# A change to a kernel

A Trainium2 kernel in Tile. Each change is traced through the code before it is run; then its result is given, and at the end why.

## The inputs

From the reference program:

~~~python
D_MODEL = 2048
BATCH = 1
SEQ = 256
DEPTH = 1
RET_HEADS = 8
RET_QK_DIM = 128
RET_V_DIM = 256
RET_CHUNK = 128
RET_ROPE_BASE = 10000.0
SWA_Q_HEADS = 32
SWA_KV_HEADS = 8
SWA_HEAD_DIM = 64
SWA_WINDOW = 128
SWA_BLOCK = 128
D_FF = 5632
NORM_EPS = 1e-6
NEG_INF = -1e30
RET_QK_W = RET_HEADS * RET_QK_DIM
RET_V_W = RET_HEADS * RET_V_DIM
SWA_Q_W = SWA_Q_HEADS * SWA_HEAD_DIM
SWA_KV_W = SWA_KV_HEADS * SWA_HEAD_DIM
IN_SIZES = [RET_QK_W, RET_QK_W, RET_V_W, RET_V_W, SWA_Q_W, SWA_KV_W, SWA_KV_W, D_MODEL, D_MODEL]
IN_WIDTH = sum(IN_SIZES)
IN_SPLITS = [int(v) for v in np.cumsum(IN_SIZES)[:-1]]
N_MOD = 9
kernel_name = 'hybrid_retention_swa_macaron_adaln'
_drawn_inputs = setup_inputs
def setup_inputs(seed: int = 0) -> dict:
    key = jax.random.key(seed)
    ks = jax.random.split(key, 18)
    f32 = jnp.float32
    D = D_MODEL
    def nrm(k, shape, scale):
        return jax.random.normal(k, shape, f32) * scale
    return {
        'x': nrm(ks[0], (BATCH, SEQ, D), 1.0),
        'c': nrm(ks[1], (BATCH, D), 1.0),
        'w_ada': nrm(ks[2], (DEPTH, D, N_MOD * D), 0.5 * D ** -0.5),
        'b_ada': nrm(ks[3], (DEPTH, N_MOD * D), 0.01),
        'norm_ffn1': 1.0 + nrm(ks[4], (DEPTH, D), 0.02),
        'w_ffn1_gu': nrm(ks[5], (DEPTH, D, 2 * D_FF), D ** -0.5),
        'w_ffn1_down': nrm(ks[6], (DEPTH, D_FF, D), D_FF ** -0.5),
        'norm_mix': 1.0 + nrm(ks[7], (DEPTH, D), 0.02),
        'w_in': nrm(ks[8], (DEPTH, D, IN_WIDTH), D ** -0.5),
        'w_ret_branch': nrm(ks[9], (DEPTH, RET_V_W, D), RET_V_W ** -0.5),
        'w_swa_branch': nrm(ks[10], (DEPTH, SWA_Q_W, D), SWA_Q_W ** -0.5),
        'w_out': nrm(ks[11], (DEPTH, D, D), D ** -0.5),
        'sinks': nrm(ks[12], (DEPTH, SWA_Q_HEADS), 1.0),
        'norm_ffn2': 1.0 + nrm(ks[13], (DEPTH, D), 0.02),
        'w_ffn2_gu': nrm(ks[14], (DEPTH, D, 2 * D_FF), D ** -0.5),
        'w_ffn2_down': nrm(ks[15], (DEPTH, D_FF, D), D_FF ** -0.5),
        'norm_final': 1.0 + nrm(ks[16], (D,), 0.02),
    }
def setup_inputs(seed=0):
    import zlib
    import numpy as np
    out = dict(_drawn_inputs(seed))
    spreads = {}
    factors = {'b_ada': 6.85,
     'norm_ffn1': 8.0,
     'norm_mix': 8.0,
     'sinks': 64.0,
     'norm_ffn2': 21.86,
     'norm_final': 8.57}
    for name, (base, spread) in spreads.items():
        noise = np.random.default_rng([zlib.crc32(name.encode()), seed]).standard_normal(out[name].shape)
        drawn = base * np.exp(spread * noise) if base else spread * noise
        out[name] = __import__('jax').numpy.asarray(drawn.astype(out[name].dtype))
    for name, factor in factors.items():
        out[name] = (out[name] * factor).astype(out[name].dtype)
    return out
~~~

## The kernel

This version passes the check below. Parts that the changes do not touch are left out, as marked.

~~~python
from contextlib import ExitStack
import numpy as np
import concourse.bass as bass
import concourse.tile as tile
from concourse import mybir
from concourse._compat import with_exitstack
F32 = mybir.dt.float32
F32R = mybir.dt.float32r
U16 = mybir.dt.uint16
AF = mybir.ActivationFunctionType
ALU = mybir.AluOpType
AX = mybir.AxisListType
PSUM = bass.MemoryType.PSUM
P = 128
S = 256
D = 2048
DFF = 5632
NT = S // P
KD = D // P
KF = DFF // P
CH = 512
KB = 4
EPS = 1e-6
RAWS = 4
EARLY = 8
RH, RDK, RDV = 8, 128, 256
QH, KVH, HD = 32, 8, 64
O_RQ, O_RK, O_RV, O_RG = 0, 1024, 2048, 4096
O_SQ, O_SK, O_SV, O_GR, O_GS = 6144, 8192, 8704, 9216, 11264
C_ID = 0
C_COS = C_ID + P
C_SIN = C_COS + NT * 64
C_MASK = C_SIN + NT * 64
C_DEC = C_MASK + 3 * P
C_END = C_DEC + RH * 2 * P
# ... lines 36 to 44 left out
    before = np.where(i[None, :] > i[:, None], 0.0, -1e30).astype(f)
    lg = np.log(1.0 - 2.0 ** (-5.0 - np.arange(RH, dtype=np.float64)))
    dq = i[None, :] - i[:, None]
    dec = np.zeros((P, RH, 2, P))
# ... lines 49 to 89 left out
):
# ... lines 91 to 93 left out
    one = ctx.enter_context(tc.tile_pool(name="one", bufs=1))
    raws = ctx.enter_context(tc.tile_pool(name="raws", bufs=RAWS))
    wsp = ctx.enter_context(tc.tile_pool(name="wsp", bufs=3))
    asp = ctx.enter_context(tc.tile_pool(name="asp", bufs=2))
    slots = ctx.enter_context(tc.tile_pool(name="slots", bufs=4))
    tmp = ctx.enter_context(tc.tile_pool(name="tmp", bufs=5))
    flat = ctx.enter_context(tc.tile_pool(name="flat", bufs=3))
    back = ctx.enter_context(tc.tile_pool(name="back", bufs=4))
    two = ctx.enter_context(tc.tile_pool(name="two", bufs=2))
    psa = ctx.enter_context(tc.tile_pool(name="psa", bufs=4, space=PSUM))
    psm = ctx.enter_context(tc.tile_pool(name="psm", bufs=2, space=PSUM))
    psd = ctx.enter_context(tc.tile_pool(name="psd", bufs=2, space=PSUM))
    uid = [0]
    def nm(s):
        uid[0] += 1
        return f"{s}_{uid[0]}"
    def acc_bank():
        return psa.tile([P, CH], F32, tag="acc", name=nm("pa"))
    def bank():
        return psm.tile([P, CH], F32, tag="ps", name=nm("ps"))
    def side_bank():
        return psd.tile([P, CH], F32, tag="pd", name=nm("pd"))
    def t512():
        return tmp.tile([P, CH], F32, tag="t512", name=nm("t"))
    def a512():
        return t512()
    def slot():
        return slots.tile([P, KD * S], F32, tag="slot", name=nm("slot"))
    def small(n, tag):
        return two.tile([P, n], F32, tag=tag, name=nm(tag))
    small_c = one.tile([P, C_DEC], F32, tag="small_c", name="small_c")
    ident = small_c[:, C_ID : C_ID + P]
    c_row = one.tile([P, D], F32, tag="row", name="c_row")[0:1, :]
# ... lines 127 to 129 left out
    def small_loads():
        nc.sync.dma_start(ident, consts[:, C_ID : C_ID + P])
        for i, src in enumerate((norm_ffn1, norm_mix, norm_ffn2)):
            nc.sync.dma_start(
                rows[i * KD : (i + 1) * KD, :P], src[0].rearrange("(k p) -> k p", p=P)
            )
        nc.sync.dma_start(rows[:, P : 2 * P], b_rows[:P])
        nc.sync.dma_start(rows[: 9 * KD - P, 2 * P : 3 * P], b_rows[P:])
    x_sb = one.tile([P, NT, D], F32, tag="x", name="x_sb")
    eps = one.tile([P, 1], F32, tag="eps", name="eps")
# ... lines 140 to 142 left out
    sink_b = one.tile([P, QH], F32, tag="sink", name="sink_b")
    cact = one.tile([P, D], F32, tag="cact", name="cact")
# ... lines 145 to 148 left out
    gains = one.tile([P, 3, KD], F32, tag="gains", name="gains")
    bcols = one.tile([P, 9, KD], F32, tag="bcols", name="bcols")
# ... lines 151 to 163 left out
    modc = one.tile([P, 9, KD], F32, tag="modc", name="modc")
    AQ = 4
    def ada_load(m, k, w, loads=1):
        src = w_ada[(m * KD + k) * P : (m * KD + k + 1) * P, :]
        for i in range(loads):
            at = slice(i * D // loads, (i + 1) * D // loads)
            nc.sync.dma_start(w[:, at], src[:, at])
    def ada_pass(k, w, sums, q, passes=AQ):
        at = slice(q * D // passes, (q + 1) * D // passes)
        nc.vector.tensor_tensor_reduce(
            out=w[:, at],
            in0=w[:, at],
            in1=cact[:, at],
            scale=1.0,
            scalar=0.0,
            op0=ALU.mult,
            op1=ALU.add,
            accum_out=sums[:, k, q : q + 1],
        )
    def ada_sums():
        return two.tile([P, KD, AQ], F32, tag="sums", name=nm("sums"))
    def ada_end(m, ks, sums, i=None, passes=AQ):
        dest = modc[:, m, ks]
        nc.vector.tensor_reduce(out=dest, in_=sums[:, ks, :passes], axis=AX.X, op=ALU.add)
        nc.vector.tensor_add(dest, dest, bcols[:, m, ks])
        if i is not None:
            nc.vector.tensor_mul(dest, dest, gains[:, i, ks])
    def raw_row():
        raw = raws.tile([P, KB, CH], F32, tag="raw", name=nm("raw"))
        return raw.rearrange("p k n -> p (k n)")
    def two_rows():
        both = slot()
        turn = [both[:, :D], both[:, D:]]
        def place():
            turn.append(turn.pop(0))
            return turn[-1]
        return place
    def conditioning(outputs, place, behind):
        tiles = [(m, k) for m, _, _ in outputs for k in range(KD)]
        held = {}
        step = 0
        for m, gain, row in outputs:
            sums = ada_sums()
            for k in range(KD):
                for q in range(AQ):
# ... lines 209 to 222 left out
                    yield
    def gate_out(m, row):
        ps = bank()
        nc.tensor.transpose(ps[:KD, :P], modc[:, m, :], ident)
        flat = t512()[:KD, :P]
        nc.scalar.mul(flat, ps[:KD, :P], row)
        nc.gpsimd.dma_start(gate_d[m // 3].rearrange("(k p) -> k p", p=P), flat)
    def gate_row():
        return one.tile([P, D], F32, tag="row", name=nm("row"))
    gate_d = [tc.dram_tile([D], F32, name=f"gate_d{i}") for i in range(3)]
    def gate_load(row, m):
        return nc.gpsimd.dma_start(row, gate_d[m // 3][None, :].broadcast_to([P, D]))
    pace = {"steps": iter(()), "rate": 0.0, "due": 0.0, "behind": None}
    def set_pace(outputs, halves, place, ahead):
        assert next(pace["steps"], None) is None
        pace["steps"] = conditioning(outputs, place, pace["behind"])
        pace["rate"] = len(outputs) * KD * AQ / halves
        pace["due"] = 0.0
        pace["ahead"] = ahead
    def tick():
        pace["due"] += pace["rate"]
        while pace["due"] >= 1.0:
            pace["due"] -= 1.0
            next(pace["steps"], None)
    turns = []
    def turn_step():
        for one_turn in list(turns):
            if next(one_turn, turns) is turns:
                turns.remove(one_turn)
    def soon(one_turn):
        next(one_turn)
        turns.append(one_turn)
    side = []
    def step():
        while side:
            try:
                next(side[0])
                break
            except StopIteration:
                side.pop(0)
    def load(w, kb, c0):
        raw = raws.tile([P, KB, CH], F32, tag="raw", name=nm("raw"))
        nc.sync.dma_start(
            raw,
            w[kb * KB * P : (kb + 1) * KB * P, c0 : c0 + CH].rearrange(
                "(k p) n -> p k n", p=P
            ),
        )
        return raw
    def products(banks, ah, al, wh, wl, starts, ends, halves=range(NT)):
        n = ah.shape[1]
        for j in range(n):
            first, last = starts and j == 0, ends and j == n - 1
            for t in halves:
                ts = slice(t * P, (t + 1) * P)
                ps = banks[t]
                nc.tensor.matmul(ps, ah[:, j, ts], wh[:, j, :], start=first, stop=False)
                nc.tensor.matmul(ps, al[:, j, ts], wh[:, j, :], start=False, stop=False)
                nc.tensor.matmul(ps, ah[:, j, ts], wl[:, j, :], start=False, stop=last)
    def split(pool, tag, src, n, hi_engine="act"):
        k = src.shape[1]
        hi = pool.tile([P, 2, n], F32R, tag=tag + "h", name=nm(tag + "h"))[:, :k, :]
        lo = pool.tile([P, 2, n], F32R, tag=tag + "l", name=nm(tag + "l"))[:, :k, :]
        cast.append(nc.scalar.copy(hi, src).ins)
        del cast[:-1]
        nc.vector.tensor_sub(lo, src, hi.bitcast(F32))
        return hi, lo
    cast = []
    def pair_tile():
        return asp.tile([P, 2, CH], F32, tag="a", name=nm("a"))
    class Held:
        def __init__(self):
            self.hi = one.tile([P, KD, S], F32R, tag="hh", name=nm("hh"))
            self.lo = one.tile([P, KD, S], F32R, tag="hl", name=nm("hl"))
        def pair(self, k2):
            return self.hi[:, 2 * k2 : 2 * k2 + 2, :], self.lo[:, 2 * k2 : 2 * k2 + 2, :]
    class Whole:
        def __init__(self, tiles):
            self.tiles = tiles
        def pair(self, k2, home=None):
            t = self.tiles[k2 * 2 // KD]
            j = (2 * k2) % KD
            v = t.rearrange("p (k s) -> p k s", s=S)[:, j : j + 2, :]
            if home is None:
                both = pair_tile()
                home = [both[:, i].bitcast(F32R) for i in range(2)]
            hi, lo = (one_half.rearrange("p (k s) -> p k s", k=2) for one_half in home)
            nc.scalar.copy(hi, v)
            nc.vector.tensor_sub(lo, v, hi.bitcast(F32))
            return hi, lo
    def gemm_part(act, w, col0s, banks, kb, KT, ahead=None):
        pairs = [act.pair(kb * 2 + h) for h in range(2)]
# ... lines 315 to 327 left out
    def gemm(act, w, col0s, KT=KD, ahead=None):
        banks = [[acc_bank() for _ in range(NT)] for _ in col0s]
        for kb in range(KT // KB):
            gemm_part(act, w, col0s, banks, kb, KT, None if kb else ahead)
            step()
        return banks
    def home_tile():
        return slots.tile([P, 2, KD * P], F32R, tag="slot", name=nm("home"))
    def views_of(home):
        return [home[:, i].rearrange("p (k n) -> p k n", n=CH) for i in range(2)]
    def home_views():
        return views_of(home_tile())
    def at_first_use(make):
        made = []
        def get():
            if not made:
                made.append(make())
            return made[0]
        return get
    def weight(w, kb, c0, home=None):
        raw = load(w, kb, c0)
        def part(h):
            src = raw[:, 2 * h : 2 * h + 2, :]
            if home is None:
                return split(wsp, "w", src, CH)
            hi, lo = (home[i][:, 2 * h : 2 * h + 2, :] for i in range(2))
            nc.scalar.copy(hi, src)
            nc.vector.tensor_sub(lo, src, hi.bitcast(F32))
            return hi, lo
        return part
    def weight_by_parts(w, kb, c0, home=None):
        raw = load(w, kb, c0)
        made = {}
        def high(h):
            if home is None:
                made[h] = [
                    wsp.tile([P, 2, CH], F32R, tag=tag, name=nm(tag)) for tag in ("wh", "wl")
                ]
            else:
                views = home()
                made[h] = [view[:, 2 * h : 2 * h + 2, :] for view in views]
            nc.scalar.copy(made[h][0], raw[:, 2 * h : 2 * h + 2, :])
        def low(h):
            hi, lo = made[h]
            pace["behind"] = nc.vector.tensor_sub(
                lo, raw[:, 2 * h : 2 * h + 2, :], hi.bitcast(F32)
            )
        return high, low, made
    def transpose_to(dest, src_of, n, ps=None):
        ps = ps or bank()
        for j in range(n):
            nc.tensor.transpose(ps[:, j * P : (j + 1) * P], src_of(j), ident)
        nc.any.tensor_copy(dest, ps[:, : n * P])
    def words(t):
        return t.bitcast(U16).rearrange("p (n i) -> p n i", i=2)
    def turn_by_dma(dest, src, pool=flat, tag="flat"):
        held = {}
        def apart():
            planes = pool.tile([P, CH], F32, tag=tag, name=nm("flat"))
            planes = planes.bitcast(U16).rearrange("p (i n) -> p i n", i=2)
            with tc.issue_after(cast[-1]):
                for i in range(2):
                    nc.scalar.copy(planes[:, i, :], words(src)[:, :, i])
            held["planes"] = planes
        def turn():
            turned = back.tile([P, 2, KB, P], U16, tag="back", name=nm("back"))
            nc.sync.dma_start_transpose(
                turned.rearrange("p i k n -> p (i k) n"),
                held["planes"].rearrange("p i n -> p (i n)"),
            )
            held["turned"] = turned
        into = dest.bitcast(U16).rearrange("p k (s i) -> p k s i", i=2)
        def together():
            with tc.issue_after(cast[-1]):
                for i in range(2):
                    nc.scalar.copy(into[:, :, :, i], held["turned"][:, i])
        return apart, turn, together
    def rsqrt(v, n):
        r = small(n, f"rs{n}")
        q = small(n, f"rq{n}")
        nc.scalar.activation(r, v, AF.Sqrt)
        nc.vector.reciprocal(r, r)
        nc.vector.tensor_mul(q, r, r)
        nc.vector.tensor_mul(q, q, v)
        nc.vector.tensor_scalar(
            out=q, in0=q, scalar1=-0.5, scalar2=1.5, op0=ALU.mult, op1=ALU.add
        )
        nc.vector.tensor_mul(r, r, q)
        return r
    def flat_tile():
        return flat.tile([P, CH], F32, tag="flat", name=nm("flat"))
    def square_sum(dest, src, unread=side_bank):
        nc.scalar.activation(unread(), src, AF.Square, accum_out=dest)
    def root_table():
        nc.scalar.activation(small(1, "root"), eps, AF.Abs_reciprocal_sqrt)
    def mean_of_three(ssq, t):
        b = small(1, "base")
        nc.vector.tensor_reduce(
            out=b, in_=ssq[:, t * 4 : t * 4 + 3], axis=AX.X, op=ALU.add
        )
        nc.vector.tensor_scalar(
            out=b, in0=b, scalar1=1.0 / D, scalar2=EPS, op0=ALU.mult, op1=ALU.add
        )
        return b
    HALF = -0.5
    class Root:
        def __init__(self, ssq, t):
            self.base = mean_of_three(ssq, t)
            self.last = ssq[:, t * 4 + 3 : t * 4 + 4]
            self.r, self.v, self.q = (small(1, tag) for tag in ("rs1", "var", "rq1"))
        def root(self):
            nc.scalar.activation(
                self.r, self.last, AF.Abs_reciprocal_sqrt, bias=self.base, scale=1.0 / D
            )
        def mean(self):
            nc.vector.tensor_scalar(
                out=self.v, in0=self.last, scalar1=1.0 / D, scalar2=self.base,
                op0=ALU.mult, op1=ALU.add,
            )
        def near(self):
            nc.vector.scalar_tensor_tensor(
                out=self.q, in0=self.v, scalar=self.r, in1=self.r, op0=ALU.mult, op1=ALU.mult
            )
        def nearer(self):
            nc.vector.scalar_tensor_tensor(
                out=self.r, in0=self.q, scalar=-3.0, in1=self.r, op0=ALU.add, op1=ALU.mult
            )
        def all(self):
            for piece in (self.root, self.mean, self.near, self.nearer):
                piece()
            return self.r
    def modulated(held, k, src, m_shift, act=False):
        h = t512()[:, :S]
        scale = modc[:, m_shift + 1, k : k + 1]
        shift = modc[:, m_shift, k : k + 1]
        if act:
            nc.scalar.activation(h, src, AF.Identity, bias=shift, scale=scale)
        else:
            nc.vector.tensor_scalar(
                out=h, in0=src, scalar1=scale, scalar2=shift, op0=ALU.mult, op1=ALU.add
            )
        nc.scalar.copy(held.hi[:, k, :], h)
        nc.vector.tensor_sub(held.lo[:, k, :], h, held.hi[:, k, :].bitcast(F32))
    def add_gated(bank, t, c0, gate, ssq):
        y = t512()
        xs = x_sb[:, t, c0 : c0 + CH]
        nc.vector.tensor_mul(y, bank, gate[:, c0 : c0 + CH])
        nc.vector.tensor_add(xs, xs, y)
        ci = c0 // CH
        square_sum(ssq[:, t * 4 + ci : t * 4 + ci + 1], xs)
    def later(work, then=None, quick=False):
        (a0, t0, m0), (a1, t1, m1) = work
        order = [a0, a1, None, None, None, t0, t1, None, m0]
        for f in order[:7] + order[7 + quick :]:
            yield
            if f is not None:
                f()
        m1()
        if then is not None:
            then()
    def later_by_pairs(work):
        for apart, _, _ in work:
            apart()
        for _ in range(5):
            yield
        for a in range(0, len(work), 2):
            for which in (1, 2):
                yield
                for parts in work[a : a + 2]:
                    parts[which]()
    def later_by_three(work):
        (a0, t0, m0), (a1, t1, m1), (a2, t2, m2), (a3, t3, m3) = work
        yield
        for fs in (
            (a0,), (a1,), (a2,), (), (t0, t1), (t2,), (a3,), (m0,), (m1,), (m2,), (), (t3,),
            (), (m3,),
        ):
            for f in fs:
                f()
            yield
    def later_at_once(work):
        for which, steps in enumerate((4, 1, 0)):
            for parts in work:
                parts[which]()
            for _ in range(steps):
                yield
    def swiglu_up(banks_g, banks_u, tiles, ci, parts=None, by_dma=False):
        k0 = ci * KB
        dest = tiles[k0 // KD].rearrange("p (k s) -> p k s", s=S)
        kk = k0 % KD
        work = []
# ... lines 519 to 535 left out
        if work:
            turns.append(later(work))
    def ffn_up(held, w, tiles, first, bg=None, turned=(), ahead=None):
        for ci in range(first, DFF // CH):
            bg = bg or gemm(held, w, [ci * CH])[0]
            bu = gemm(held, w, [DFF + ci * CH], ahead=ahead)[0]
            swiglu_up(bg, bu, tiles, ci, by_dma=ci in turned)
            bg = ahead = None
    ORDERED = {mybir.EngineType.PE, mybir.EngineType.DVE, mybir.EngineType.Activation}
    def spare_of(held):
        return [
            t[:, KD // 2 :, :].rearrange("p (k a) s -> p k (a s)", a=2)
            for t in (held.hi, held.lo)
        ]
    def down_product(act, w, gate, KT, spare, before, after):
# ... lines 551 to 560 left out
        with tc.manual_schedule(engines=ORDERED):
# ... lines 562 to 564 left out
            def place(kb, h):
                if kb >= a:
                    halves = home[:, (kb - a) * 2 + h].rearrange("p (i n) -> p i n", i=2)
                    return [halves[:, i] for i in range(2)]
                if kb == a - 1:
                    return None
                return [back.tile([P, CH], F32R, tag="back", name=nm("back")) for _ in range(2)]
# ... lines 572 to 585 left out
            def last(t, which):
                for kb, h, (wh, wl) in which:
                    products(
                        banks[1], *pairs[kb][h], wh, wl, kb + h == 0, kb == b and h == 1, [t]
                    )
# ... lines 591 to 596 left out
            def gated(t):
                y[t] = t512()
                nc.vector.tensor_mul(y[t], banks[1][t], gate[:, c0 : c0 + CH])
            def added(t):
                xs = x_sb[:, t, c0 : c0 + CH]
                nc.vector.tensor_add(xs, xs, y[t])
            def squared(t):
                square_sum(
                    ssq[:, t * 4 + 3 : t * 4 + 4], x_sb[:, t, c0 : c0 + CH], flat_tile
                )
# ... lines 607 to 611 left out
    ORDER = """
# ... lines 613 to 620 left out
    ON_ACT = (2, 3, 3, 3, 2, 3, 3, 3)
    def into_norm(m_shift, w, c0, c1):
# ... lines 623 to 625 left out
        parts = {}
        def before():
            wt = weight(w, 0, c0, home_views())
            for h in range(2):
                parts[0, h] = wt(h)
        def after(roots, adding, tail):
# ... lines 632 to 637 left out
            def norm(t, kb):
                xn[t, kb] = flat_tile()
                xs = x_sb[:, t, kb * CH : (kb + 1) * CH]
                nc.vector.tensor_scalar(
                    out=xn[t, kb], in0=xs, scalar1=roots[t].r, scalar2=HALF,
                    op0=ALU.mult, op1=ALU.mult,
                )
            def turn(t, kb):
                ps[t, kb] = bank(), side_bank()
                for j in range(KB):
                    js = slice(j * P, (j + 1) * P)
                    to = ps[t, kb][j >= ON_ACT[t * 4 + kb]]
                    nc.tensor.transpose(to[:, js], xn[t, kb][:, js], ident)
# ... lines 651 to 670 left out
            def of_held(t, kb):
                ks, ts = slice(kb * KB, (kb + 1) * KB), slice(t * P, (t + 1) * P)
                h4 = hs[t, kb].rearrange("p (k s) -> p k s", s=P)
                return h4, held.hi[:, ks, ts], held.lo[:, ks, ts]
            def high(t, kb):
                h4, hi, _ = of_held(t, kb)
                nc.scalar.copy(hi, h4)
            def low(t, kb):
                h4, hi, lo = of_held(t, kb)
                nc.vector.tensor_sub(lo, h4, hi.bitcast(F32))
            def head(t, kb, h):
                if not banks:
                    banks.extend(acc_bank() for _ in range(NT))
                k2 = kb * 2 + h
                products(
                    banks, *held.pair(k2), *parts[kb, h], k2 == 0, 2 * k2 + 2 == KD, [t]
                )
# ... lines 688 to 708 left out
    part = [slot() for _ in range(3)]
    tiles = [slot(), part[0]]
    ring = [tiles[0][:, :D], tiles[0][:, D:]]
    beside = [pair_tile() for _ in range(2)]
    behind = [[back.tile([P, CH], F32, tag="back", name=nm("back")) for _ in range(NT)] for _ in range(2)]
    def part_of(n):
        if n < 2:
            return behind[n]
        if n >= 14:
            return [beside[n - 14][:, t, :] for t in range(NT)]
        at = ((n - 2) % 4) * NT * CH
        return [part[(n - 2) // 4][:, at + t * CH : at + (t + 1) * CH] for t in range(NT)]
# ... lines 721 to 723 left out
    def place(m, k):
        if k < 1:
            rows_of[m, k] = raw_row()
        else:
            ring.append(ring.pop(0))
            rows_of[m, k] = ring[-1]
        ada_load(m, k, rows_of[m, k], 2 if k < 2 else 1)
# ... lines 731 to 760 left out
        for ci in range(4):
# ... lines 762 to 771 left out
    def load_blocks(n, ks):
        raw = raws.tile([P, KB, CH], F32, tag="raw", name=nm("raw"))
        c0 = (n % 2) * DFF + (n // 2) * CH
        nc.sync.dma_start(
            raw[:, : len(ks), :],
            gu[ks[0] * P : (ks[-1] + 1) * P, c0 : c0 + CH].rearrange("(k p) n -> p k n", p=P),
        )
        return raw
# ... lines 780 to 789 left out
        for raw, part in pieces:
# ... lines 791 to 804 left out
    def to_parts(n):
        for p, b in zip(part_of(n), banks.pop(n)):
            if n in moved:
                nc.vector.tensor_add(p, p, b)
            else:
                nc.scalar.copy(p, b)
        moved.add(n)
    ROWS_FFN1 = [(2, None, 0.5), (4, 1, None), (3, None, None)]
    row_ring = []
    def place_row():
        return row_ring[0]() if row_ring else raw_row()
    for _ in group(groups[0]):
        pass
    for g, ks in enumerate(groups):
# ... lines 819 to 825 left out
        for i, n in enumerate(order):
# ... lines 827 to 836 left out
            elif n % 2:
                swiglu_up(
                    banks.pop(n - 1),
                    banks.pop(n),
                    tiles,
                    n // 2,
# ... lines 843 to 845 left out
    gate = gate_row()
    tiles.append(slot())
    row_ring.append(two_rows())
    pace["rate"] = (192 - 32) / 117
    pace["ahead"] = AQ
    ffn_up(held, gu, tiles, EARLY, turned=range(EARLY, DFF // CH - 1))
    gate_in = gate_load(gate, 2)
    wi = w_in[0]
    held, head, ahead, *calls = into_norm(3, wi, O_SK, O_SV)
    down_product(Whole(tiles), dn, gate, KF, spare_of(held), *calls)
    dec = one.tile([P, D], F32, tag="row", name="dec")
    nc.gpsimd.dma_start(dec, consts[:, C_DEC:])
    set_pace([(7, 2, None), (6, None, None), (5, None, 1.0)], 262, raw_row, 2)
    def in_chunk(c0):
        return gemm(held, wi, [c0])[0]
    with tc.issue_after(gate_in.ins):
        nc.gpsimd.dma_start(small_c[:, C_COS:], consts[:, C_COS:C_DEC])
        nc.gpsimd.dma_start(sink_b, sinks.broadcast_to([P, QH]))
    kvs = slot()
    skt = kvs[:, : KVH * S].rearrange("p (h s) -> p h s", h=KVH)
    sv = kvs[:, KVH * S : KVH * S + NT * CH].rearrange("p (t n) -> p t n", t=NT)
    b = head
    work = []
    for t in range(NT):
        for g in range(2):
            kd = t512()
            nc.vector.tensor_copy(
                kd.rearrange("p (h a d) -> p h a d", h=4, a=2),
                b[t][:, g * 256 : (g + 1) * 256]
                .rearrange("p (h d) -> p h d", h=4)[:, :, None, :]
                .broadcast_to([P, 4, 2, HD]),
            )
            work.append(
                turn_by_dma(skt[:, g * 4 : g * 4 + 4, t * P : (t + 1) * P], kd)
            )
    turns.append(later_by_three(work))
    b = gemm(held, wi, [O_SV], ahead=ahead)[0]
    for t in range(NT):
        nc.any.tensor_copy(sv[:, t, :], b[t])
    qo = slot().rearrange("p (k s) -> p k s", s=S)
    mask = small_c[:, C_MASK : C_MASK + 3 * P]
    def window_weights(pair):
        kv = pair // 2
        lg = pair_tile()[:, :, : 3 * P]
        both = [side_bank() for _ in range(2)]
        halves = [slice(i * HD, (i + 1) * HD) for i in range(2)]
        with tc.high_priority(offset=300):
            for ps, hs in zip(both, halves):
                nc.tensor.matmul(
                    ps[:, :P], qo[hs, pair, :P], skt[hs, kv, :P], start=True, stop=True
                )
            for ps, hs in zip(both, halves):
                nc.tensor.matmul(
                    ps[:, P : 3 * P], qo[hs, pair, P:], skt[hs, kv, :], start=True, stop=True
                )
        for i, ps in enumerate(both):
            nc.vector.scalar_tensor_tensor(
                out=lg[:, i, :],
                in0=ps[:, : 3 * P],
                scalar=HD**-0.5,
                in1=mask,
                op0=ALU.mult,
                op1=ALU.add,
            )
        mx = small(4, "mx")
        m2 = mx.rearrange("p (t i) -> p t i", t=2)
        nc.vector.tensor_reduce(out=m2[:, 0, :], in_=lg[:, :, :P], axis=AX.X, op=ALU.max)
        nc.vector.tensor_reduce(out=m2[:, 1, :], in_=lg[:, :, P:], axis=AX.X, op=ALU.max)
        sb = sink_b[:, 2 * pair : 2 * pair + 2]
        nc.vector.tensor_tensor(
            out=m2, in0=m2, in1=sb[:, None, :].broadcast_to([P, 2, 2]), op=ALU.max
        )
        ng = small(4, "ng")
        nc.vector.tensor_scalar(out=ng, in0=mx, scalar1=-1.0, scalar2=None, op0=ALU.mult)
        se = small(4, "se")
        nc.vector.tensor_tensor(
            out=se.rearrange("p (t i) -> p t i", t=2),
            in0=ng.rearrange("p (t i) -> p t i", t=2),
            in1=sb[:, None, :].broadcast_to([P, 2, 2]),
            op=ALU.add,
        )
        nc.scalar.activation(se, se, AF.Exp)
        sm = small(4, "sm")
        for t in range(2):
            for i in range(2):
                seg = lg[:, i, :P] if t == 0 else lg[:, i, P:]
                z = 2 * t + i
                nc.scalar.activation(
                    seg, seg, AF.Exp, bias=ng[:, z : z + 1], accum_out=sm[:, z : z + 1]
                )
        nc.vector.tensor_add(sm, sm, se)
        nc.vector.reciprocal(sm, sm)
        for t in range(2):
            for i in range(2):
                seg = lg[:, i, :P] if t == 0 else lg[:, i, P:]
                z = 2 * t + i
                nc.vector.tensor_scalar(
                    out=seg, in0=seg, scalar1=sm[:, z : z + 1], scalar2=None, op0=ALU.mult
                )
        return lg
    def window_values(pair, lg):
        kv = pair // 2
        prs = []
        for i in range(2):
            pr = a512()
            transpose_to(
                pr[:, : 3 * P], lambda j: lg[:, i, j * P : (j + 1) * P], 3, bank()
            )
            prs.append(pr)
        po = bank()
        vs = slice(kv * HD, (kv + 1) * HD)
        halves = [slice(i * HD, (i + 1) * HD) for i in range(2)]
        with tc.high_priority(offset=300):
            for hs, pr in list(zip(halves, prs))[::-1]:
                nc.tensor.matmul(
                    po[hs, :P], sv[:, 0, vs], pr[:, :P], start=True, stop=True
                )
            for t in range(2):
                for hs, pr in list(zip(halves, prs))[::-1]:
                    nc.tensor.matmul(
                        po[hs, P:S],
                        sv[:, t, vs],
                        pr[:, (t + 1) * P : (t + 2) * P],
                        start=t == 0,
                        stop=t == 1,
                    )
        nc.any.tensor_copy(qo[:, pair, :], po[:, :S])
    before = []
    def window(pair):
        lg = window_weights(pair)
        yield
        if before:
            window_values(*before.pop())
        before.append((pair, lg))
        if pair == QH // 2 - 1:
            yield
            window_values(*before.pop())
        yield
    for ci in range(4):
        b = in_chunk(O_SQ + ci * CH)
        work = []
        for t in range(NT):
            u = t512()
            nc.any.tensor_copy(u, b[t])
            work.append(turn_by_dma(qo[:, ci * 4 : ci * 4 + 4, t * P : (t + 1) * P], u))
        pairs = range(ci * 4, ci * 4 + 4)
        soon(later(work, lambda pairs=pairs: side.extend(window(pair) for pair in pairs)))
    qk = slot().rearrange("p (a h s) -> p a h s", a=2, h=RH)
    kept = set()
    for a, off in ((0, O_RQ), (1, O_RK)):
        for ci in range(2):
            b = in_chunk(off + ci * CH)
            work = []
            for t in range(NT):
                u = t512()
                v = t512()
                p4 = b[t].rearrange("p (h a d) -> p h a d", h=4, a=2)
                u4 = u.rearrange("p (h a d) -> p h a d", h=4, a=2)
                v4 = v.rearrange("p (h a d) -> p h a d", h=4, a=2)
                cos = small_c[:, C_COS + t * 64 : C_COS + (t + 1) * 64]
                sin = small_c[:, C_SIN + t * 64 : C_SIN + (t + 1) * 64]
                nc.vector.tensor_mul(
                    u.rearrange("p (g d) -> p g d", d=64),
                    b[t].rearrange("p (g d) -> p g d", d=64),
                    cos[:, None, :].broadcast_to([P, 8, 64]),
                )
                for i in range(2):
                    nc.vector.tensor_mul(
                        v4[:, :, i, :],
                        p4[:, :, 1 - i, :],
                        sin[:, None, :].broadcast_to([P, 4, 64]),
                    )
                nc.vector.tensor_sub(u4[:, :, 0, :], u4[:, :, 0, :], v4[:, :, 0, :])
                nc.vector.tensor_add(u4[:, :, 1, :], u4[:, :, 1, :], v4[:, :, 1, :])
                work.append(
                    turn_by_dma(qk[:, a, ci * 4 : ci * 4 + 4, t * P : (t + 1) * P], u)
                )
            soon(later(work, lambda heads=(a, ci): kept.add(heads)))
    vo = slot().rearrange("p (t n) -> p t n", t=NT)
    def retention(h):
        assert {(0, h // 4), (1, h // 4)} <= kept
        ps = side_bank()
        nc.tensor.matmul(
            ps[:, :S], qk[:, 1, h, :P], qk[:, 0, h, :], start=True, stop=True
        )
        nc.tensor.matmul(
            ps[:, S : S + P], qk[:, 1, h, P:], qk[:, 0, h, P:], start=True, stop=True
        )
        sc = a512()
        dh = dec[:, h * S : (h + 1) * S]
        nc.vector.tensor_mul(sc[:, :S], ps[:, :S], dh)
        nc.vector.tensor_mul(sc[:, S : S + P], ps[:, S : S + P], dh[:, :P])
        yield
        hv = slice(h * RDV, (h + 1) * RDV)
        po = side_bank()
        nc.tensor.matmul(po[:, :RDV], sc[:, :P], vo[:, 0, hv], start=True, stop=True)
        nc.tensor.matmul(po[:, RDV:], sc[:, P:S], vo[:, 0, hv], start=True, stop=False)
        nc.tensor.matmul(
            po[:, RDV:], sc[:, S : S + P], vo[:, 1, hv], start=False, stop=True
        )
        v = small(NT, "rvar")
        junk = a512()
        for t in range(NT):
            nc.scalar.activation(
                junk[:, t * RDV : (t + 1) * RDV],
                po[:, t * RDV : (t + 1) * RDV],
                AF.Square,
                accum_out=v[:, t : t + 1],
            )
        nc.vector.tensor_scalar(
# ... lines 1056 to 1067 left out
    for ci in range(4):
# ... lines 1069 to 1072 left out
    def gates(p):
        sg = slot().rearrange("p (g i t n) -> p g i t n", g=2, i=2, t=NT)
        for g, off in ((0, O_GR), (1, O_GS)):
            for i in range(2):
                b = in_chunk(off + (2 * p + i) * CH)
                for t in range(NT):
                    nc.scalar.activation(sg[:, g, i, t, :], b[t], AF.Sigmoid)
        return sg
# ... lines 1081 to 1084 left out
    for ci in range(4):
        b = in_chunk(O_RG + ci * CH)
        work = []
# ... lines 1088 to 1092 left out
        soon(later(work, quick=ci == 3))
# ... lines 1094 to 1097 left out
    for p in range(2):
        sg = first if p == 0 else gates(p)
        c0s = [(2 * p + i) * CH for i in range(2)]
        for g, a, w in ((1, a_swa, w_swa_branch), (0, a_ret, w_ret_branch)):
            assert g == 1 or not turns
            banks = gemm(a, w[0], c0s)
            for i in range(2):
                for t in range(NT):
                    nc.vector.tensor_mul(sg[:, g, i, t, :], sg[:, g, i, t, :], banks[i][t])
        work = []
        for i in range(2):
            for t in range(NT):
                m = sg[:, 0, i, t, :]
                nc.vector.tensor_add(m, m, sg[:, 1, i, t, :])
                k0 = (2 * p + i) * KB
                dest = mt[:, k0 : k0 + KB, t * P : (t + 1) * P]
                if p == 0 or i == 1:
                    work.append(turn_by_dma(dest, m, tmp, "t512"))
                    continue
                transpose_to(dest, lambda j: m[:, j * P : (j + 1) * P], KB)
        soon(later_by_pairs(work) if p == 0 else later_at_once(work))
    gate_load(gate, 5)
    a_m = Whole([mt.rearrange("p k s -> p (k s)")])
    held, head, ahead, *calls = into_norm(6, w_ffn2_gu[0], 0, DFF)
    down_product(a_m, w_out[0], gate, KD, spare_of(held), *calls)
    gate = gate_row()
    tiles = [slot() for _ in range(3)]
    set_pace([(8, None, 0.5)], 160, raw_row, 2)
    ffn_up(held, w_ffn2_gu[0], tiles, 0, head, range(DFF // CH - 1), ahead)
    gf = one.tile([P, KD * S], F32, tag="hh", name="gf")[:, :D]
    spare = one.tile([P, 2, KD * P], F32R, tag="hl", name="spare")
    nc.gpsimd.dma_start(gf, norm_final[None, :].broadcast_to([P, D]))
    gate_load(gate, 8)
    def final(roots, adding, tail):
        for t in range(NT):
            o = [t512() for _ in range(4)]
            def scaled(ci):
                cs = slice(ci * CH, (ci + 1) * CH)
                if ci != 1:
                    nc.vector.tensor_mul(o[ci], x_sb[:, t, cs], gf[:, cs])
                else:
                    nc.vector.scalar_tensor_tensor(
                        out=o[ci], in0=x_sb[:, t, cs], scalar=HALF, in1=gf[:, cs],
                        op0=ALU.mult, op1=ALU.mult,
                    )
# ... lines 1143 to 1164 left out
_INS = [
# ... lines 1166 to 1183 left out
_OUTS = [((1, S, D), "float32")]
def kernel(**inputs):
# ... lines 1186 to 1195 left out
    for name, v in given.items():
        a = _np.ascontiguousarray(v)
        arrays[f"in_{name}_dram"] = a
        args.append(
            nc.dram_tensor(
# ... lines 1201 to 1203 left out
    for i, (shape, dtype) in enumerate(_OUTS):
        dt = _mybir.dt.from_np(_np.dtype(dtype))
        args.append(nc.dram_tensor(f"out_{i}_dram", shape, dt, kind="ExternalOutput").ap())
# ... lines 1207 to 1212 left out
~~~

## The check

Each version is built for the chip and then run in the instruction-level simulator with its race detector on. The run must end, and the outputs must be finite and agree with the reference within bounds. A version can fail by a data race, a semaphore race, a deadlock, NaN or inf, wrong values, a read of memory that it has not written, or a refusal by the build. The simulator fills memory that was never written with NaN and refuses most reads of bytes that still belong to an earlier tile. Tile gives a tile its slot at its first write; tiles of one tag take their slots in the order in which the code first writes them, while other ready work may be reordered; a deadlock over slots is found when the kernel is built.

## Change 1, to the kernel above

~~~diff
--- before.py
+++ after.py
@@ -285,9 +285,10 @@
         lo = pool.tile([P, 2, n], F32R, tag=tag + "l", name=nm(tag + "l"))[:, :k, :]
         cast.append(nc.scalar.copy(hi, src).ins)
         del cast[:-1]
-        nc.vector.tensor_sub(lo, src, hi.bitcast(F32))
+        low.append(nc.vector.tensor_sub(lo, src, hi.bitcast(F32)).ins)
+        del low[:-1]
         return hi, lo
-    cast = []
+    cast, low = [], []
     def pair_tile():
         return asp.tile([P, 2, CH], F32, tag="a", name=nm("a"))
     class Held:
@@ -853,9 +854,13 @@
     wi = w_in[0]
     held, head, ahead, *calls = into_norm(3, wi, O_SK, O_SV)
     down_product(Whole(tiles), dn, gate, KF, spare_of(held), *calls)
-    dec = one.tile([P, D], F32, tag="row", name="dec")
-    nc.gpsimd.dma_start(dec, consts[:, C_DEC:])
-    set_pace([(7, 2, None), (6, None, None), (5, None, 1.0)], 262, raw_row, 2)
+    x_d = tc.dram_tile([NT, P, D], F32, name="x_d")
+    for t in range(NT):
+        nc.gpsimd.dma_start(x_d[t], x_sb[:, t, :])
+    soft = one.tile([P, NT * D], F32, tag="x", name="soft")
+    planes_of = one.tile([P, D], F32, tag="row", name="planes_of")
+    RATE_SOFT, RATE_AFTER = 0.15, 0.98
+    set_pace([(7, 2, None), (6, None, None), (5, None, 1.0)], 192 / 0.98, raw_row, 2)
     def in_chunk(c0):
         return gemm(held, wi, [c0])[0]
     with tc.issue_after(gate_in.ins):
@@ -884,103 +889,133 @@
         nc.any.tensor_copy(sv[:, t, :], b[t])
     qo = slot().rearrange("p (k s) -> p k s", s=S)
     mask = small_c[:, C_MASK : C_MASK + 3 * P]
-    def window_weights(pair):
-        kv = pair // 2
-        lg = pair_tile()[:, :, : 3 * P]
-        both = [side_bank() for _ in range(2)]
-        halves = [slice(i * HD, (i + 1) * HD) for i in range(2)]
+    QUADS, HQ = QH // 4, 4
+    W3 = 3 * P
+    logits = soft[:, : HQ * W3].rearrange("p (h n) -> p h n", h=HQ)
+    turned_p = soft[:, HQ * W3 : 2 * HQ * W3].rearrange("p (h b q) -> p h b q", h=HQ, b=3)
+    planes = planes_of.bitcast(U16)[:, : 4 * HQ // 2 * W3].rearrange(
+        "p (a i n) -> p a i n", a=2, i=2
+    )
+    halves = [slice(i * HD, (i + 1) * HD) for i in range(2)]
+    asked, dec = set(), []
+    def quad_weights(g):
+        assert g // 2 in asked
+        late = [side_bank() for _ in range(2)]
+        early_q = bank()
         with tc.high_priority(offset=300):
-            for ps, hs in zip(both, halves):
-                nc.tensor.matmul(
-                    ps[:, :P], qo[hs, pair, :P], skt[hs, kv, :P], start=True, stop=True
-                )
-            for ps, hs in zip(both, halves):
-                nc.tensor.matmul(
-                    ps[:, P : 3 * P], qo[hs, pair, P:], skt[hs, kv, :], start=True, stop=True
-                )
-        for i, ps in enumerate(both):
+            for a in range(2):
+                for i, hs in enumerate(halves):
+                    nc.tensor.matmul(
+                        early_q[:, (2 * a + i) * P : (2 * a + i + 1) * P],
+                        qo[hs, 2 * g + a, :P], skt[hs, g, :P], start=True, stop=True,
+                    )
+            for a in range(2):
+                for i, hs in enumerate(halves):
+                    nc.tensor.matmul(
+                        late[a][:, i * S : (i + 1) * S],
+                        qo[hs, 2 * g + a, P:], skt[hs, g, :], start=True, stop=True,
+                    )
+        for dest, ps, m in (
+            (logits[:, :, :P], early_q, mask[:, :P]),
+            (logits[:, :2, P:], late[0], mask[:, P:]),
+            (logits[:, 2:, P:], late[1], mask[:, P:]),
+        ):
+            h, n = dest.shape[1:]
             nc.vector.scalar_tensor_tensor(
-                out=lg[:, i, :],
-                in0=ps[:, : 3 * P],
+                out=dest,
+                in0=ps.rearrange("p (h n) -> p h n", h=h),
                 scalar=HD**-0.5,
-                in1=mask,
+                in1=m[:, None, :].broadcast_to([P, h, n]),
                 op0=ALU.mult,
                 op1=ALU.add,
             )
-        mx = small(4, "mx")
-        m2 = mx.rearrange("p (t i) -> p t i", t=2)
-        nc.vector.tensor_reduce(out=m2[:, 0, :], in_=lg[:, :, :P], axis=AX.X, op=ALU.max)
-        nc.vector.tensor_reduce(out=m2[:, 1, :], in_=lg[:, :, P:], axis=AX.X, op=ALU.max)
-        sb = sink_b[:, 2 * pair : 2 * pair + 2]
-        nc.vector.tensor_tensor(
-            out=m2, in0=m2, in1=sb[:, None, :].broadcast_to([P, 2, 2]), op=ALU.max
-        )
-        ng = small(4, "ng")
+        mx, ng, se, sm = (small(2 * HQ, tag) for tag in ("mx", "ng", "se", "sm"))
+        m2, n2, s2 = (v.rearrange("p (t i) -> p t i", t=2) for v in (mx, ng, se))
+        parts_of = (logits[:, :, :P], logits[:, :, P:])
+        for t, of_t in enumerate(parts_of):
+            nc.vector.tensor_reduce(out=m2[:, t, :], in_=of_t, axis=AX.X, op=ALU.max)
+        sb = sink_b[:, HQ * g : HQ * (g + 1)][:, None, :].broadcast_to([P, 2, HQ])
+        nc.vector.tensor_tensor(out=m2, in0=m2, in1=sb, op=ALU.max)
         nc.vector.tensor_scalar(out=ng, in0=mx, scalar1=-1.0, scalar2=None, op0=ALU.mult)
-        se = small(4, "se")
-        nc.vector.tensor_tensor(
-            out=se.rearrange("p (t i) -> p t i", t=2),
-            in0=ng.rearrange("p (t i) -> p t i", t=2),
-            in1=sb[:, None, :].broadcast_to([P, 2, 2]),
-            op=ALU.add,
-        )
+        nc.vector.tensor_tensor(out=s2, in0=n2, in1=sb, op=ALU.add)
         nc.scalar.activation(se, se, AF.Exp)
-        sm = small(4, "sm")
-        for t in range(2):
-            for i in range(2):
-                seg = lg[:, i, :P] if t == 0 else lg[:, i, P:]
-                z = 2 * t + i
+        for t, of_t in enumerate(parts_of):
+            for i in range(HQ):
+                z = t * HQ + i
                 nc.scalar.activation(
-                    seg, seg, AF.Exp, bias=ng[:, z : z + 1], accum_out=sm[:, z : z + 1]
+                    of_t[:, i, :], of_t[:, i, :], AF.Exp,
+                    bias=ng[:, z : z + 1], accum_out=sm[:, z : z + 1],
                 )
         nc.vector.tensor_add(sm, sm, se)
         nc.vector.reciprocal(sm, sm)
-        for t in range(2):
-            for i in range(2):
-                seg = lg[:, i, :P] if t == 0 else lg[:, i, P:]
-                z = 2 * t + i
-                nc.vector.tensor_scalar(
-                    out=seg, in0=seg, scalar1=sm[:, z : z + 1], scalar2=None, op0=ALU.mult
-                )
-        return lg
-    def window_values(pair, lg):
-        kv = pair // 2
-        prs = []
-        for i in range(2):
-            pr = a512()
-            transpose_to(
-                pr[:, : 3 * P], lambda j: lg[:, i, j * P : (j + 1) * P], 3, bank()
-            )
-            prs.append(pr)
+        for t, of_t in enumerate(parts_of):
+            nc.vector.tensor_tensor(
+                out=of_t, in0=of_t,
+                in1=sm[:, t * HQ : (t + 1) * HQ][:, :, None].broadcast_to(
+                    [P, HQ, of_t.shape[2]]
+                ),
+                op=ALU.mult,
+            )
+    def quad_apart():
+        with tc.issue_after(cast[-1]):
+            for a in range(2):
+                src = logits[:, 2 * a : 2 * a + 2, :].rearrange("p h n -> p (h n)")
+                for i in range(2):
+                    nc.scalar.copy(planes[:, a, i, :], words(src)[:, :, i])
+    def quad_turn():
+        turned = [pair_tile() for _ in range(2)]
+        turned = [
+            t.rearrange("p i n -> p (i n)").bitcast(U16)[:, : 4 * W3] for t in turned
+        ]
+        for a in range(2):
+            nc.sync.dma_start_transpose(
+                turned[a].rearrange("p (k n) -> p k n", n=P),
+                planes[:, a].rearrange("p i n -> p (i n)"),
+            )
+        return turned
+    def quad_together(turned):
+        for a in range(2):
+            into = turned_p[:, 2 * a : 2 * a + 2].rearrange("p h b q -> p (h b q)")
+            with tc.issue_after(low[-1]):
+                for i in range(2):
+                    nc.vector.tensor_copy(
+                        words(into)[:, :, i], turned[a][:, i * 2 * W3 : (i + 1) * 2 * W3]
+                    )
+    def quad_values(g):
         po = bank()
-        vs = slice(kv * HD, (kv + 1) * HD)
-        halves = [slice(i * HD, (i + 1) * HD) for i in range(2)]
+        p4 = po.rearrange("p (a t q) -> p a t q", a=2, t=NT)
+        vs = slice(g * HD, (g + 1) * HD)
+        heads = turned_p.rearrange("p (a i) b q -> p a i b q", a=2)
         with tc.high_priority(offset=300):
-            for hs, pr in list(zip(halves, prs))[::-1]:
-                nc.tensor.matmul(
-                    po[hs, :P], sv[:, 0, vs], pr[:, :P], start=True, stop=True
-                )
-            for t in range(2):
-                for hs, pr in list(zip(halves, prs))[::-1]:
+            for t, blk, tv in ((0, 0, 0), (1, 1, 0), (1, 2, 1)):
+                for i in (1, 0):
                     nc.tensor.matmul(
-                        po[hs, P:S],
-                        sv[:, t, vs],
-                        pr[:, (t + 1) * P : (t + 2) * P],
-                        start=t == 0,
-                        stop=t == 1,
+                        p4[halves[i], :, t, :], sv[:, tv, vs], heads[:, :, i, blk, :],
+                        start=blk < 2, stop=blk != 1,
                     )
-        nc.any.tensor_copy(qo[:, pair, :], po[:, :S])
-    before = []
-    def window(pair):
-        lg = window_weights(pair)
-        yield
-        if before:
-            window_values(*before.pop())
-        before.append((pair, lg))
-        if pair == QH // 2 - 1:
+        nc.any.tensor_copy(
+            qo[:, 2 * g : 2 * g + 2, :].rearrange("p a s -> p (a s)"), po
+        )
+    def softmax_heads():
+        turned = {}
+        for at in range(4 * (QUADS + 1) + 1):
+            g, part = divmod(at, 4)
+            if part == 0:
+                if g >= 2:
+                    quad_values(g - 2)
+                if g < QUADS:
+                    quad_weights(g)
+            if part == 2 and g >= 1:
+                turned[g - 1] = quad_turn()
+            if part == 2 and g < QUADS:
+                quad_apart()
+            if part == 3 and g >= 1:
+                quad_together(turned.pop(g - 1))
+                if g == QUADS:
+                    dec.append(one.tile([P, D], F32, tag="row", name="dec"))
+                    nc.gpsimd.dma_start(dec[0], consts[:, C_DEC:])
             yield
-            window_values(*before.pop())
-        yield
+        pace["rate"] = RATE_AFTER
     for ci in range(4):
         b = in_chunk(O_SQ + ci * CH)
         work = []
@@ -988,8 +1023,12 @@
             u = t512()
             nc.any.tensor_copy(u, b[t])
             work.append(turn_by_dma(qo[:, ci * 4 : ci * 4 + 4, t * P : (t + 1) * P], u))
-        pairs = range(ci * 4, ci * 4 + 4)
-        soon(later(work, lambda pairs=pairs: side.extend(window(pair) for pair in pairs)))
+        def asking(ci=ci):
+            asked.add(ci)
+            if ci == 0:
+                pace["rate"] = RATE_SOFT
+                side.append(softmax_heads())
+        soon(later(work, asking))
     qk = slot().rearrange("p (a h s) -> p a h s", a=2, h=RH)
     kept = set()
     for a, off in ((0, O_RQ), (1, O_RK)):
@@ -1032,7 +1071,7 @@
             ps[:, S : S + P], qk[:, 1, h, P:], qk[:, 0, h, P:], start=True, stop=True
         )
         sc = a512()
-        dh = dec[:, h * S : (h + 1) * S]
+        dh = dec[0][:, h * S : (h + 1) * S]
         nc.vector.tensor_mul(sc[:, :S], ps[:, :S], dh)
         nc.vector.tensor_mul(sc[:, S : S + P], ps[:, S : S + P], dh[:, :P])
         yield
@@ -1117,6 +1156,9 @@
                 transpose_to(dest, lambda j: m[:, j * P : (j + 1) * P], KB)
         soon(later_by_pairs(work) if p == 0 else later_at_once(work))
     gate_load(gate, 5)
+    x_sb = one.tile([P, NT, D], F32, tag="x", name="x_sb")
+    for t in range(NT):
+        nc.gpsimd.dma_start(x_sb[:, t, :], x_d[t])
     a_m = Whole([mt.rearrange("p k s -> p (k s)")])
     held, head, ahead, *calls = into_norm(6, w_ffn2_gu[0], 0, DFF)
     down_product(a_m, w_out[0], gate, KD, spare_of(held), *calls)
~~~

### Trace

1. The hunks, in order.
 - `split` keeps its last `tensor_sub` in a new list `low`.
 - After the first `down_product`: `x_sb` is copied to DRAM tile `x_d`. `soft` takes tag "x" and `planes_of` takes tag "row" (one buffer each). The early `dec` goes, and the pace changes.
 - The window code becomes `quad_weights`, `quad_apart`, `quad_turn`, `quad_together`, `quad_values` and `softmax_heads`. They touch two psd banks, psm banks, two "a" tiles, `soft`, `planes_of` and eight-wide small tiles.
 - `asking` starts one side generator.
 - `retention` reads `dec[0]`.
 - `x_sb` is made again under tag "x" and reloaded from `x_d`.

2. `low` and `cast`. Can `low[-1]` meet an empty list? `quad_together` runs only from `step()` after Q chunk 0 was asked. The body of `gemm_part` is partly left out, but `split` fills `low` and `cast` together, and `cast[-1]` already depends on it. The functions named `low` in `weight_by_parts` and `after` are local to their own scopes.

3. Tag "x". The old x is read by `nc.gpsimd.dma_start(x_d[t], x_sb[:, t, :])`, emitted before the first write of `soft`, so the slot passes only after those reads. `soft` is 4096 floats. `logits` is 4*384 = 1536 and `turned_p` another 1536, so both fit. The new `x_sb` is filled by `nc.gpsimd.dma_start(x_sb[:, t, :], x_d[t])`, and Tile follows the dependency through `x_d`. `add_gated` and the later closures look up `x_sb` when called, so they see the new tile. Closed by the late binding.

4. Loop of `softmax_heads`, 37 trips.
 - at=0: `quad_weights(0)`. at=2: `quad_apart`. at=4: `quad_weights(1)`, after the planes of quad 0 were taken. at=6: `quad_turn` of 0, then `quad_apart(1)`. at=7: `quad_together` of 0. at=8: `quad_values(0)`, `quad_weights(2)`.
 - Middle, at=19: together of 3; at=20 values 3; at=23 together of 4. `turned_p` is read before it is overwritten.
 - Last: at=34 turns 7; at=35 together of 7, then `dec`; at=36 values 7.
 `assert g // 2 in asked`: quads consume a Q chunk per 8 steps, while a gemm chunk is 4 steps, so asking stays ahead.

5. Layout of the turn. Each `planes[:, a]` holds 2*768 = 1536 u16 per partition, and four such rows fill 3072 of 4096. `turned` is 1536 u16 in a pair tile of 2048, seen as 12 blocks of 128. Half `i` is `i*768:(i+1)*768`, two heads by three blocks, matching `(h b q)`. Source and destination of the copies are both 768 long. The two "a" tiles are read at part 3, one step after they were written.

6. `dec`. Does `retention` index an empty list? `step()` finishes `side[0]` first, and `softmax_heads` appends `dec` at trip 35. The lines that queue `retention` are left out. With first-in order in `side`, `dec[0]` exists. `planes_of` has its last reader at trip 34, before the `dec` load.

7. Pace. The rate is 192/(192/0.98) = 0.98. Counting two ticks per gemm part and column, the printed gemms give SV 8, SQ 32, rope 32, RV 32, gates 64, RG 32 and branches 64, in all 264, close to the old constant 262. With about 76 ticks at 0.15 the sum is 188*0.98 + 11.4, about 195, above 192. The body that ticks is partly left out, and nothing printed contradicts this sum.

8. `quad_values`. Output `p4[halves[i], :, t, :]` is 64 partitions by 256 columns, in two runs of 128; the moving operand is `[P, 2, 128]`. K is the full 128 partitions, so the two halves are column tiles on separate quadrants. Block 1 starts and block 2 ends the t=1 columns. The start of block 1 clears bits over t=0, whose data is already final and stays. The copy to `qo` matches the `(a s)` order.

9. `quad_weights`, the matmuls. The stationary and moving operands are `qo[hs, 2 * g + a, :P]` and `skt[hs, g, :P]`, with `hs` 0:64 for i=0 and 64:128 for i=1. These are two row tiles of the array. Where do they write? `early_q[:, (2 * a + i) * P : ...]`: columns 0:128 from rows 0-63, 128:256 from rows 64-127, 256:384 from rows 0-63, 384:512 from rows 64-127. All four go to one bank on all 128 partitions.
 Then `late[a][:, i * S : (i + 1) * S]`: both row tiles into one bank, columns 0:256 and 256:512.

10. Is anything between those neighbours? The removed code had `both = [side_bank() for _ in range(2)]` and `zip(both, halves)`, so each row tile had its own bank. That separation went with the removed block. The new inner loop puts i=0 and i=1 side by side on the tensor queue, with disjoint columns and no data dependency. Tile keeps two TensorE writes to one bank in queue order only.
 The Trainium skill (PSUM) states that different row tiles may not access one bank at the same time, that software must prevent it, and that two such writes into one bank and quadrant raise the collision error, disjoint columns being no protection for a wide write. The skill's TensorE page states that matmuls in different row groups run concurrently, about 4 ns apart, so queue order does not keep the 128- and 256-column writes apart. The suspicion stays open as a bank conflict.

11. Remaining operands. `scalar_tensor_tensor` has one PSUM input and a broadcast SBUF mask, shapes `[P, 4, 128]` and `[P, 2, 256]` on both sides. The softmax product has `sm` broadcast over the last dimension, all fp32 in SBUF. Small tiles of eight are written by the reduces and by `accum_out` before they are read. The "row" and "x" orders show no cycle: each later owner is first written after the earlier owner's last reader is emitted.

12. Weighing. Layout, slot order, pace and tile life close on the printed lines. What remains is step 9: adjacent matmuls of two row tiles writing one PSUM bank, first in `early_q` at quad 0, then in `late`, on every quad. It would be met at the first quad. The doubt is whether the simulator's detector models concurrent row tiles for these fp32 matmuls; if it does not, the values are right and the version would pass. The forecast is a PSUM bank conflict.

Verdict before the run: it fails with a data race (chance of passing: 40 in 100).

### Result

The version failed with a data race.

~~~text
PsumBankConflict: PSUM bank conflict (core 0): PE WRITE(ps_1226_6905) and the earlier PE WRITE(ps_1226_6905) both use PSUM bank 4, partitions 0-31, and nothing orders them: the earlier instruction is PE instruction #3776 and engine PE is only synchronized with PE instructions through #3763. PSUM collision: two Tensor Engine matmuls from different row tiles (stationary operands at SBUF partitions 0 and 64, tiling mode 64x128) write the same PSUM bank quadrant (partitions 0-127 and 0-127) without ordering. The PE array runs different row tiles of one tiling mode concurrently; on trn2 this is NRT error 1004 (PSUM_COLLISION) at 4 or more fp32 columns per matmul and silently wrong sums at 1-2 columns.
Prior Instruction I-6906 :  PE Matmult wait:S[Activation_49]>=599 out=[dt.float32@ps_1226_6905_set:[[512, 128], [1, 128]]] in=[dt.float32@slot_1097_6198_set:[[4096, 64], [1, 128]], dt.float32@slot_1126_6360_set:[[4096, 64], [1, 128]]] start_tensor_calc=True stop_tensor_calc=True tile_size=(64, 128) tile_position=(0, 0) 
Current Instruction I-6907 :  PE Matmult out=[dt.float32@ps_1226_6905_set+128:[[512, 128], [1, 128]]] in=[dt.float32@slot_1097_6198_set+262144:[[4096, 64], [1, 128]], dt.float32@slot_1126_6360_set+262144:[[4096, 64], [1, 128]]] start_tensor_calc=True stop_tensor_calc=True tile_size=(64, 128) tile_position=(64, 0) 
~~~

## Trying a fix

Steps 9 and 10 found it: I-6906 and I-6907 are quad 0's first two `early_q` matmuls, from row tiles at partitions 0 and 64, both in bank 4. `late[a]` repeats the slip. Each row tile needs its own banks, so both are now indexed by `i`.

~~~diff
--- before.py
+++ after.py
@@ -902,10 +902,11 @@
         assert g // 2 in asked
         late = [side_bank() for _ in range(2)]
-        early_q = bank()
+        early = [bank() for _ in range(2)]
+        by_half = logits.rearrange("p (a i) n -> p a i n", i=2)
         with tc.high_priority(offset=300):
             for a in range(2):
                 for i, hs in enumerate(halves):
                     nc.tensor.matmul(
-                        early_q[:, (2 * a + i) * P : (2 * a + i + 1) * P],
+                        early[i][:, a * P : (a + 1) * P],
                         qo[hs, 2 * g + a, :P], skt[hs, g, :P], start=True, stop=True,
                     )
@@ -913,11 +914,12 @@
                 for i, hs in enumerate(halves):
                     nc.tensor.matmul(
-                        late[a][:, i * S : (i + 1) * S],
+                        late[i][:, a * S : (a + 1) * S],
                         qo[hs, 2 * g + a, P:], skt[hs, g, :], start=True, stop=True,
                     )
         for dest, ps, m in (
-            (logits[:, :, :P], early_q, mask[:, :P]),
-            (logits[:, :2, P:], late[0], mask[:, P:]),
-            (logits[:, 2:, P:], late[1], mask[:, P:]),
+            (by_half[:, :, 0, :P], early[0][:, :S], mask[:, :P]),
+            (by_half[:, :, 1, :P], early[1][:, :S], mask[:, :P]),
+            (by_half[:, :, 0, P:], late[0], mask[:, P:]),
+            (by_half[:, :, 1, P:], late[1], mask[:, P:]),
         ):
             h, n = dest.shape[1:]
~~~

Each bank now receives one row tile only: 256 columns in `early[i]`, 512 in `late[i]`. The `(a i)` view returns them to the same head order. The quad takes both `psm` buffers instead of one, but `quad_values` copies its bank out beforehand, and the new tiles wait on no later tile, so no slot cycle appears. A value fault later in the quads could have been hidden by the early stop; the traced layout makes that unlikely. Chance of passing: 83 in 100.

The patched version passed the check.

The run confirms that one bank per row tile closes the conflict and that the heads still land in order; the patched version was not run on a chip. It cures the fault. It gives up room in `psm`: `early` takes both buffers with 256 of 512 columns used in each, and the mask step takes four instructions instead of three. The `late` hunk was never tested alone.

## Why change 1 failed

The deciding rule stands on the Trainium skill's PSUM page: two TensorE writes from different row tiles into one bank and quadrant collide when they are in flight at the same time, disjoint columns included, and software must keep them apart. Before the change, `zip(both, halves)` gave each half its own bank. A chip would be harmed: the skill measured error 1004 at 4 or more fp32 columns, and these writes have 128 (not run on a chip).

The trace in hindsight. Steps 9 and 10 decided it, and they hold.

One number is false. Step 5: "four such rows fill 3072", said of rows of 1536; two of 1536 (four planes of 768) make 3072. The conclusion that they fit in 4096 stands.

The doubt in step 12, whether the detector models concurrent row tiles, is settled: it does. Steps 2, 6 and 7 rested partly on left-out lines (`gemm_part`, the queueing of `retention`, and the RV gemm, which step 7 wrongly counts among the printed ones), so step 12 goes too far in saying that all but step 9 closes on the printed lines. The patched version leaves the lines they examined as they were and passed, so in the simulator nothing there failed.

To carry over. When matmuls whose operands start at different partitions with K below 128 are given new output places or a new order, check that no two row tiles of one tiling mode write the same PSUM bank and quadrant without a wait for completion or an explicit drain between them, since disjoint columns and queue order do not separate them.
